# A change to a kernel

A Trainium2 kernel in Tile. Each change is traced through the code before it is run; then its result is given, and at the end why.

## The inputs

From the reference program:

~~~python
D_MODEL = 1024
BATCH = 1
SEQ = 1024
DEPTH = 1
DEC_BATCH = 8
DEC_SEQ = 16
PAST_LEN = 512
CHUNK = 64
EPS = 1e-6
SSD_HEADS = 16
SSD_HEAD_DIM = 64
D_SSM = SSD_HEADS * SSD_HEAD_DIM
SSD_GROUPS = 2
D_STATE = 128
CONV_W = 4
D_CONV = D_SSM + 2 * SSD_GROUPS * D_STATE
FOX_HEADS = 8
FOX_HEAD_DIM = 64
D_FOX = FOX_HEADS * FOX_HEAD_DIM
Q_BLOCK = 128
D_MIX = D_SSM + D_FOX
SPLIT_SIZES = (D_SSM, D_CONV, SSD_HEADS, D_FOX, D_FOX, D_FOX, FOX_HEADS)
D_IN_PROJ = sum(SPLIT_SIZES)
D_FF = 4 * D_MODEL
kernel_name = "hybrid_ssd_fox_streaming_step"
_first_inputs = setup_inputs
_narrow_inputs = setup_inputs
~~~

The reference program's inputs, by name, type and shape:

~~~text
x_prompt: float32 [1, 1024, 1024]
x_sample: float32 [8, 16, 1024]
cache_k: float32 [1, 8, 512, 8, 64]
cache_v: float32 [1, 8, 512, 8, 64]
cache_logf: float32 [1, 8, 512, 8]
state_ssm: float32 [1, 8, 16, 64, 128]
state_conv: float32 [1, 8, 3, 1536]
norm1_w: float32 [1, 1024]
w_in: float32 [1, 1024, 4120]
conv_w: float32 [1, 4, 1536]
conv_b: float32 [1, 1536]
dt_bias: float32 [1, 16]
A_log: float32 [1, 16]
D_skip: float32 [1, 16]
ssd_norm_w: float32 [1, 1024]
f_bias: float32 [1, 8]
q_norm_w: float32 [1, 64]
k_norm_w: float32 [1, 64]
w_out: float32 [1, 1536, 1024]
norm2_w: float32 [1, 1024]
w_up: float32 [1, 1024, 4096]
w_down: float32 [1, 4096, 1024]
~~~

## The kernel

This version passes the check below. Parts that the changes do not touch are left out, as marked.

~~~python
from contextlib import ExitStack, contextmanager
import concourse.bass as bass
import concourse.tile as tile
from concourse import mybir
F32 = mybir.dt.float32
BF16 = mybir.dt.bfloat16
F32R = mybir.dt.float32r
I32 = mybir.dt.int32
AF = mybir.ActivationFunctionType
ALU = mybir.AluOpType
AX = mybir.AxisListType
PSUM = bass.MemoryType.PSUM
DRAM = bass.MemoryType.DRAM
P = 128
D_MODEL = 1024
SEQ = 1024
NB = 8
TS = 16
PAST = 512
T = SEQ + NB * TS
NT = T // P
NTP = SEQ // P
TB = 384
NTB = T // TB
KD = D_MODEL // P
HS = 16
HF = 8
DF = 4096
EPS = 1e-6
NEG = -1e30
NS = 2
MS = 5
NX = 5
MA = 2
MB = 0
FS = 6.0
M1 = 7
GS = 1
GB = 2
MY = 2
SB = 4
XB = 1
UT = "dumc"
DT = "so"
class Parts:
    def __init__(self, hi, lo):
        self.hi, self.lo = hi, lo
    def __getitem__(self, i):
        part, k = i
        return self.hi[:, k] if part == 0 else self.lo[k // 2][:, k % 2]
class Trunk:
    def __init__(self, nc, tc, I, O):
        self.nc, self.tc, self.I, self.O = nc, tc, I, O
        self.n = 0
    def pool(self, name, bufs=1, side="left", space=None):
        kw = dict(name=name, bufs=bufs, reuse_waits="tile")
        if space is not None:
            kw["space"] = space
        else:
            kw["side"] = side
        g = self.tc.tile_pool(**kw)
        return g
    def t(self, pool, shape, dt, tag, bufs=None):
        self.n += 1
        kw = {} if bufs is None else {"bufs": bufs}
        return pool.tile(shape, dt, tag=tag, name=f"{tag}_{self.n}", **kw)
    def psum(self, tag):
        if tag == "t" and self.turn:
            tag = self.turn[0]
            self.turn = self.turn[::-1]
        return self.t(self.pp[tag], [P, 512], F32, tag)
    @contextmanager
    def later(self, by=1000000):
        self.tc.cur_priority += by
        try:
            yield
        finally:
            self.tc.cur_priority -= by
    def rsqrt(self, pool, v, out, n):
        nc = self.nc
        ti = self.t(pool, [P, n], I32, "rs_i")
        y = self.t(pool, [P, n], F32, "rs_y")
        a = self.t(pool, [P, n], F32, "rs_a")
        xh = self.t(pool, [P, n], F32, "rs_x")
        nc.vector.tensor_scalar(ti, v.bitcast(I32), 1, None, op0=ALU.logical_shift_right)
        nc.vector.tensor_scalar(y.bitcast(I32), ti, -1.0, float(0x5F3759DF), op0=ALU.mult, op1=ALU.add)
        nc.vector.tensor_scalar(xh, v, -0.5, None, op0=ALU.mult)
        for it in range(3):
            nc.vector.tensor_tensor(a, y, y, op=ALU.mult)
            nc.vector.tensor_tensor(a, a, xh, op=ALU.mult)
            nc.vector.scalar_tensor_tensor(out if it == 2 else y, a, 1.5, y, op0=ALU.add, op1=ALU.mult)
    def split(self, src, n, raw_pool, pool, tag, bufs, lo="v"):
        nc = self.nc
        raw = self.t(raw_pool, [P, n], F32, "wraw")
        nc.sync.dma_start(raw, src)
        w = self.t(pool, [P, 2, n], F32R, tag, bufs)
        nc.scalar.activation(w[:, 0, :], raw, AF.Copy)
        eng = nc.vector if lo == "v" else nc.gpsimd
        eng.tensor_tensor(w[:, 1, :], raw, w[:, 0, :].bitcast(F32), op=ALU.subtract)
        return w
    def mm(self, out, lhsT, rhs, start, stop):
        self.nc.tensor.matmul(out, lhsT, rhs, start=start, stop=stop)
    def consts(self):
        nc, I = self.nc, self.I
# ... lines 105 to 112 left out
        ones = c["ones"] = onesr.bitcast(F32)
        nc.scalar.activation(self.t(p, [P, 1], F32, "act"), ones[:, 0:1], AF.Copy)
        ident = c["ident"] = self.t(p, [P, P], F32, "ident")
        nc.gpsimd.affine_select(ident, ones, pattern=[[-1, P]], compare_op=ALU.is_equal,
                                fill=0.0, base=0, channel_multiplier=1)
# ... lines 118 to 126 left out
        nc.gpsimd.affine_select(tri, ones, pattern=[[1, P]], compare_op=ALU.is_ge,
                                fill=0.0, base=0, channel_multiplier=-1)
        sl = c["sl"] = self.t(p, [P, P], F32, "sl")
        nc.gpsimd.affine_select(sl, ones, pattern=[[-1, P]], compare_op=ALU.is_gt,
                                fill=0.0, base=0, channel_multiplier=1)
        bon = c["bon"] = self.t(self.cp, [P, P], F32, "bon")
        nc.gpsimd.affine_select(bon, ones, pattern=[[-TS, NB], [0, TS]], compare_op=ALU.is_ge,
                                fill=0.0, base=0, channel_multiplier=1)
# ... lines 135 to 139 left out
    def params(self):
        nc, I, cp = self.nc, self.I, self.cp
        nc.sync.dma_start(self.bias24, I["bias24"].partition_broadcast(P))
        self.dsk = self.t(cp, [P, 8], F32, "dsk")
        nc.sync.dma_start(self.dsk, I["dsk"])
        self.snw = self.t(cp, [P, 8], F32, "snw")
        nc.sync.dma_start(self.snw, I["snw"])
        nc.vector.tensor_scalar(self.snw, self.snw, 0.5, None, op0=ALU.mult)
        self.w2 = self.t(self.cp0, [P, KD], F32, "w2")
        nc.sync.dma_start(self.w2, I["n2w"])
    def hi_tile(self, tb, dt):
        return self.t(self.xa if tb == 0 else self.xp, [P, KD, TB], dt, f"xh{tb}", 1)
    def lo_tile(self, tb, i, dt):
        return self.t(self.xa if tb == 0 else self.xp, [P, 2, TB], dt, f"xl{tb}{i}", 1)
    def load_x(self, tb, pr):
        nc, I = self.nc, self.I
# ... lines 156 to 174 left out
        ps = self.psum("t")
# ... lines 176 to 180 left out
        self.rsqrt(pr, v, r, 3)
    def bcast_tok(self, pool, r, out, tag="t", dg=None):
        nc = self.nc
        rp = self.t(pool, [P, 2, 3], F32R, "rp", 1)
        nc.vector.tensor_copy(rp[:, 0], r)
        nc.vector.tensor_tensor(rp[:, 1], r, rp[:, 0].bitcast(F32), op=ALU.subtract)
        ps = self.psum(tag)
        for i in range(2):
            d = self.t(pool, [P, 3, P], F32R, "diag", 2) if dg is None else dg[i]
            nc.vector.tensor_tensor(d, self.c["ident"].unsqueeze(1).to_broadcast([P, 3, P]),
                                    rp[:, i].bitcast(F32).unsqueeze(2).to_broadcast([P, 3, P]), op=ALU.mult)
            self.mm(ps[:, :TB], self.c["onesr"], d.rearrange("p a b -> p (a b)"), i == 0, i == 1)
        nc.scalar.activation(out, ps[:, :TB], AF.Copy)
    def qkv(self):
        nc, I, O, c = self.nc, self.I, self.O, self.c
        dp = self.dp
# ... lines 197 to 295 left out
    def gates(self):
        nc, I, O, c = self.nc, self.I, self.O, self.c
        with self.pool("g1", 1) as p:
            N = NT * 24
# ... lines 300 to 323 left out
    def scans(self):
        nc, I, c = self.nc, self.I, self.c
        cp, dp = self.cp, self.dp
        with self.pool("sc1", 1) as p:
# ... lines 328 to 416 left out
            nc.sync.dma_start(self.nckTd, nT)
    def put_row(self, k, r, src):
        d = {"q1": self.QS, "k1": self.KS}.get(k)
        if d is None:
            d = self.rows[k][:, r, :, :]
        else:
            d = d[:, d.shape[1] - 4 + r, :].rearrange("h (i t) -> h i t", t=P)
        self.nc.sync.dma_start(d.rearrange("h i t -> i h t"), src)
    def product(self, ps, ws, xh):
        for k in range(KD):
            w = ws[k // 4]
            o = (k % 4) * P
            self.mm(ps[:, :TB], w[:, 0, o:o + P], xh[0, k], k == 0, False)
            self.mm(ps[:, :TB], w[:, 0, o:o + P], xh[1, k], False, False)
            self.mm(ps[:, :TB], w[:, 1, o:o + P], xh[0, k], False, k == KD - 1)
    def dense_in(self, order):
        nc, I, O, c = self.nc, self.I, self.O, self.c
        p = self.dtmp
        for cb in order:
# ... lines 436 to 472 left out
            yield 11.7
    def dense_z(self, tbs):
        nc, I = self.nc, self.I
        for cb in range(8):
# ... lines 477 to 492 left out
        for w, src in (("k", self.KS[2 * g + h]), ("q", self.QS[2 * g + h])):
# ... lines 494 to 508 left out
    def fox_max(self):
# ... lines 510 to 520 left out
        for g in range(4):
            for h in range(2):
                r = self.fox_operands(g, h, 1, p, 1)
                for bank in (((0, 0), (2, 0)), ((1, 0), (5, 1)), ((3, 0),), ((4, 0),), ((4, 1), (6, 1)),
# ... lines 525 to 528 left out
                    for i, a in bank:
                        W = (i + 1) * P
# ... lines 531 to 550 left out
        nc.vector.tensor_tensor(nm, m.unsqueeze(2).to_broadcast([P, 64, 2]), nm, op=ALU.subtract)
# ... lines 552 to 570 left out
    def fox_prompt(self):
# ... lines 572 to 574 left out
        for g in range(4):
# ... lines 576 to 599 left out
            for h in range(2):
                x, y = slice(64 * h, 64 * h + 64), slice(64 - 64 * h, 128 - 64 * h)
                r, v = ops[h], vs[h]
                for a in range(2):
                    o, li = ol[a][:, 0], ol[a][:, 1]
                    po = self.psum("mo"[a])
                    J = 4 * a + 4
# ... lines 607 to 639 left out
    def fox_sample(self):
        nc, I, c = self.nc, self.I, self.c
        p = self.fsp
        if True:
# ... lines 644 to 677 left out
            for b in range(NB):
# ... lines 679 to 684 left out
                D = self.t(p, [P, PAST + P], F32, "D")
# ... lines 686 to 730 left out
    def ssd_load(self, g, ch, sx, nb):
        nc, p = self.nc, self.sp
        acsT = self.acsTd.rearrange("(c h) t -> c h t", h=HS)
        M = self.t(p, [P, 8, P], F32, "M", 3)
        nc.sync.dma_start(M, acsT[ch, 8 * g:8 * g + 8, :].partition_broadcast(P))
        bt = self.t(p, [P, P], F32, "bt", 2)
        nc.sync.dma_start(bt, self.bcD[g][ch])
        ct = self.t(self.sps if sx else p, [P, P], F32, "ct" + sx, nb)
        nc.sync.dma_start(ct, self.bcD[2 + g][ch])
        x = self.t(p, [P, 4, P], F32, "x", 2)
        nc.sync.dma_start(x, self.xD[g][ch].rearrange("b p t -> p b t"))
        return M, bt, ct, x
    def ssd_diag(self, g, ch, sx, nb, st=None):
# ... lines 744 to 746 left out
        E = None
        if smp:
            E = self.t(self.sps, [P, 4, P], F32, "E" + sx, nb)
# ... lines 750 to 764 left out
        ps = self.psum("c")
# ... lines 766 to 771 left out
        nc.vector.tensor_tensor(M, M, cb.unsqueeze(1).to_broadcast([P, 8, P]), op=ALU.mult)
        ps = self.psum("t")
# ... lines 774 to 781 left out
        pd = self.psum("o")
# ... lines 783 to 796 left out
        nc, O, p = self.nc, self.O, self.sp
# ... lines 798 to 811 left out
    def ssd_sample(self):
        nc, I, O, c, p = self.nc, self.I, self.O, self.c, self.sps
        fl = lambda a: a.rearrange("p a b -> p (a b)")
        for g in range(2):
            y, ct, E, bk, xt = self.ssd_diag(g, NTP, "s", 1)
            D = self.t(self.dp, [NB, 4, TS, 640], F32, f"xbD{g}")
# ... lines 818 to 828 left out
            for q in range(2):
# ... lines 830 to 848 left out
                for i in range(4):
                    b = 4 * q + i
                    if b % 2 == 0:
                        S = self.t(p, [P, 640], F32R, "xb", XB)
# ... lines 853 to 866 left out
        tb, o = ch // 3, (ch % 3) * P
# ... lines 868 to 884 left out
        rv = self.t(p, [P, 6], F32, "rv", 1)
        v = self.t(p, [P, 6], F32, "v", 1)
        ps = self.psum(tag)
# ... lines 888 to 905 left out
    def out_ssd(self, tb):
        nc = self.nc
        mx = self.ms[tb]
        if tb == 1:
            x2 = Parts(self.hi_tile(0, F32), [self.lo_tile(0, i, F32) for i in range(4)])
            self.x2 = [None] + [[x2[part, k] for k in range(KD)] for part in range(2)]
        for m in range(KD):
            xx = self.t(self.dz, [P, TB], F32, "zr", 2) if tb == 0 else self.x2[tb][m]
            nc.sync.dma_start(xx, self.I["xT"][tb, :, m, :])
            ps = self.psum("d")
            for g in range(2):
# ... lines 917 to 924 left out
            if tb == 0:
                nc.scalar.dma_start(self.x2d[m], xx)
    def out_fox(self):
        nc = self.nc
        p = self.n2p
        n = 0
        mf = []
        for tb in range(NTB):
            tags = (("ka1", "kb1", "qa1"), ("qb1", "eh", "eh"), ("eh", "eh", "ol", "ol"))[tb]
            mf.append([])
            for k, tag in enumerate(tags):
                f = F32 if tag == "ol" else F32R
                m = self.t(self.fx2 if tag[1:] in ("a1", "b1") else self.fxp, [P, 2, 512], f, tag, {"eh": 4, "ol": 2}.get(tag, 1))
                m = m[:, :, 0:P if k == 3 else TB]
                src = self.mFd[k][tb][:, :, TB - P:TB] if k == 3 else self.mFd[k][tb]
                nc.sync.dma_start(m if tag == "ol" else m.bitcast(F32), src)
                mf[tb].append([(m.bitcast(F32R) if tag == "ol" else m, 0)])
        a, b = self.mo
        mf[0].append([(a[:, :, 0:TB], 0)])
        mf[1].append([(a[:, :, TB:512], 0), (b[:, :, 0:256], 128)])
        mf[2][3].insert(0, (b[:, :, 256:512], 0))
        mf[2][3][1] = (mf[2][3][1][0], 256)
        accs = [self.t(self.mtp, [P, TB], F32, f"rb{tb}", 1) for tb in range(2)]
        accs.append(self.t(self.mtp, [P, 2, TB], F32, "sq", 1)[:, 0])
        for m in range(KD):
            w = self.split(self.I["wof"][m], 512, self.wr, self.wp, "w", 4, "v")
            w2 = self.w2[:, m:m + 1]
            for tb in range(NTB):
                xx, xw, acc = self.x2[tb][m], self.xw[tb], accs[tb]
                if tb == 0:
                    nc.sync.dma_start(xx, self.x2d[m])
                ps = self.psum("dsducd"[n % 6])
                n += 1
                for k in range(4):
                    o = k * P
                    for i, (x, t) in enumerate(mf[tb][k]):
                        out = ps[:, t:t + x.shape[2]]
                        self.mm(out, w[:, 0, o:o + P], x[:, 0, :], k == 0, False)
                        self.mm(out, w[:, 0, o:o + P], x[:, 1, :], False, False)
                        self.mm(out, w[:, 1, o:o + P], x[:, 0, :], False, k == 3 and i == len(mf[tb][k]) - 1)
                nc.vector.tensor_tensor(xx, ps[:, :TB], xx, op=ALU.add)
                nc.scalar.activation(xw[:, 0, m, :], xx, AF.Copy, scale=w2)
                nc.vector.scalar_tensor_tensor(xw[:, 1, m, :], xx, w2, xw[:, 0, m, :].bitcast(F32),
                                               op0=ALU.mult, op1=ALU.subtract)
                if m == 0:
                    nc.scalar.activation(acc, xx, AF.Square)
                else:
                    sq = self.t(self.mtp, [P, 4, P], F32, "z", 2).rearrange("p a b -> p (a b)")[:, 0:TB]
                    nc.scalar.activation(sq, xx, AF.Square)
                    nc.gpsimd.tensor_tensor(acc, acc, sq, op=ALU.add)
        for tb in range(NTB):
            ps = self.psum("tos"[tb])
            for j in range(3):
                self.mm(ps[:, j:j + 1], accs[tb][:, j * P:(j + 1) * P], self.c["ones"][:, 0:1], True, True)
            v = self.t(p, [P, 3], F32, "n2v", 2)
            rv = self.t(p, [P, 3], F32, "n2r", 2)
            nc.vector.tensor_scalar(v, ps[:, 0:3], 1.0 / D_MODEL, EPS, op0=ALU.mult, op1=ALU.add)
            self.rsqrt(p, v, rv, 3)
            self.bcast_tok(p, rv, self.r2b[:, tb * TB:(tb + 1) * TB], "tos"[tb])
    def mlp(self):
        nc, I, O = self.nc, self.I, self.O
        NG = DF // 512
        wp, wr = self.wp, self.wr
        with self.pool("mh", 6) as hp, self.pool("mt", 2) as p:
            hid = {}
            def up(f):
                ws = [self.split(I["wu"][f, :, i * 512:(i + 1) * 512], 512, wr, wp, "w", 4) for i in range(2)]
                h = hid[f] = self.t(hp, [P, 2, T], F32R, "h")
                for tb in range(NTB):
                    ps = self.psum(UT[(3 * f + tb) % len(UT)])
                    xw = self.xw[tb]
                    for k in range(KD):
                        o = (k % 4) * P
                        w = ws[k // 4]
                        self.mm(ps[:, :TB], w[:, 0, o:o + P], xw[:, 0, k, :], k == 0, False)
                        self.mm(ps[:, :TB], w[:, 0, o:o + P], xw[:, 1, k, :], False, False)
                        self.mm(ps[:, :TB], w[:, 1, o:o + P], xw[:, 0, k, :], False, k == KD - 1)
                    ts = slice(tb * TB, (tb + 1) * TB)
                    r = self.t(p, [P, TB], F32, "r")
                    nc.vector.tensor_tensor(r, ps[:, :TB], self.r2b[:, ts], op=ALU.mult)
                    nc.vector.scalar_tensor_tensor(r, r, 0.0, r, op0=ALU.max, op1=ALU.mult)
                    nc.scalar.activation(h[:, 0, ts], r, AF.Copy)
                    nc.gpsimd.tensor_tensor(h[:, 1, ts], r, h[:, 0, ts].bitcast(F32), op=ALU.subtract)
            def down(g):
                for m in range(KD):
                    w = self.split(I["wd"][g, :, m * 512:(m + 1) * 512], 512, wr, wp, "w", 4)
                    for tb in range(NTB):
                        ts = slice(tb * TB, (tb + 1) * TB)
                        ps = self.psum(DT[(3 * m + tb) % len(DT)])
                        for k in range(4):
                            o = k * P
                            h = hid[4 * g + k]
                            self.mm(ps[:, :TB], w[:, 0, o:o + P], h[:, 0, ts], k == 0, False)
                            self.mm(ps[:, :TB], w[:, 0, o:o + P], h[:, 1, ts], False, False)
                            self.mm(ps[:, :TB], w[:, 1, o:o + P], h[:, 0, ts], False, k == 3)
                        xx = self.x2[tb][m]
                        nc.vector.tensor_tensor(xx, ps[:, :TB], xx, op=ALU.add)
                        if g == NG - 1:
                            nc.sync.dma_start(O["yT"][m * P:(m + 1) * P, ts], xx)
                for k in range(4):
                    del hid[4 * g + k]
            for f in range(4):
                up(f)
            for g in range(NG):
                if g + 1 < NG:
                    up(4 * g + 4)
                    up(4 * g + 5)
                down(g)
                if g + 1 < NG:
                    up(4 * g + 6)
                    up(4 * g + 7)
    def beside(self, a, b, n):
        for _ in a:
            for _ in range(n):
                next(b, None)
            yield
    def weave(self, dense, chain):
        for _ in chain:
            pass
        with self.later():
            for _ in dense:
                pass
    def build(self):
        nc, tc, I, O = self.nc, self.tc, self.I, self.O
        from itertools import chain
        with ExitStack() as es:
            self.cp0 = es.enter_context(self.pool("const0"))
            c1 = ExitStack()
            self.cp = cp = c1.enter_context(self.pool("const1", 1, "right"))
            self.dp = dp = es.enter_context(self.tc.tile_pool(name="dram", bufs=1, space=DRAM))
            pb = es.enter_context(self.pool("psb", 2, space=PSUM))
            s3, s12 = ExitStack(), ExitStack()
            pt = s3.enter_context(self.pool("pst", 1, space=PSUM))
            self.turn = "tc"
            pc = s12.enter_context(self.pool("psc", 2, space=PSUM))
            self.pp = {"d": pb, "t": pt, "c": pt, "s": pc, "o": pc}
            ld = lambda pl, nm, shape, src: (lambda t: (nc.sync.dma_start(t, src), t)[1])(self.t(pl, shape, F32, nm))
# ... lines 1062 to 1066 left out
            self.decs = self.t(cp, [P, NB, HS], F32, "decs")
            self.xD = [self.t(dp, [NT, 4, P, P], F32, f"xD{g}") for g in range(2)]
            self.zD = [[self.t(dp, [3, 4, P, P], F32, f"zD{g}{tb}") for tb in range(NTB)] for g in range(2)]
            self.bcD = [self.t(dp, [NT, P, P], F32, f"bcD{g}") for g in range(4)]
            self.x2d = [self.t(dp, [P, TB], F32, f"x2d{m}") for m in range(KD)]
            self.yD = [[self.t(dp, [P, 4, P], F32, f"yD{g}{ch}") for ch in range(NT)] for g in range(2)]
            self.ms, self.sq, self.mo = {}, {}, []
            self.mFd = [[self.t(dp, [P, 2, TB], F32, f"mFd{g}{tb}") for tb in range(NTB)] for g in range(4)]
            ws, xs = ExitStack(), ExitStack()
            self.wp = ws.enter_context(self.pool("w", 4, "right"))
            self.wr = ws.enter_context(self.pool("wr", 3, "right"))
            self.xa = ws.enter_context(self.pool("xa", 1, "right"))
            self.xp = xs.enter_context(self.pool("xh", 1, "right"))
            self.r1b = self.t(self.xp, [P, T], F32, "r1b")
            self.cF = self.t(cp, [P, NTP, HF], F32, "cF")
            self.nlc = self.t(cp, [P, NTP, HF], F32, "nlc")
            self.qkTd = self.t(dp, [P, 2, 4, P], F32, "qkTd")
# ... lines 1084 to 1149 left out
            def some_fox(step):
                while step > 0:
                    u = next(fp, None)
                    if u is None:
                        break
                    step -= u
# ... lines 1156 to 1163 left out
            with self.later():
                for tb in range(NTB):
                    self.out_ssd(tb)
            fr_.close()
            p4.close()
            xs.close()
            x2p = ws.enter_context(self.pool("x2", 1, "right"))
            x20 = self.t(x2p, [P, KD, TB], F32, "x20")
            self.x2[0] = [x20[:, k] for k in range(KD)]
            xwp = ws.enter_context(self.pool("xw", 1, "right"))
            self.xw = [self.t(xwp, [P, 2, KD, TB], F32R, f"xw{tb}") for tb in range(NTB)]
            self.r2b = self.t(xwp, [P, T], F32, "r2b")
            with self.pool("n2", 1) as self.n2p:
                with self.later():
                    self.out_fox()
            fx_.close()
            mt.close()
            with self.later():
                self.mlp()
            ws.close()
            c1.close()
            s3.close()
def layout(inp):
    import numpy as np
    g = {k: np.asarray(v) for k, v in inp.items()}
    a = {}
    x = np.concatenate([g["x_prompt"].reshape(SEQ, D_MODEL), g["x_sample"].reshape(NB * TS, D_MODEL)], 0)
    a["xT"] = x.T.reshape(KD, P, NTB, TB).transpose(2, 1, 0, 3)
    w = g["w_in"][0]
    oz, oc, od, oq, ok, ov, of = 0, 1024, 2560, 2576, 3088, 3600, 4112
    gs = []
    for i in range(4):
        cols = [w[:, o + i * P:o + (i + 1) * P] for o in (oq, ok, ov)]
        if i == 0:
            cols = [w[:, od:od + 16], w[:, of:of + 8]] + cols
        m = np.concatenate(cols, 1)
        gs.append(m.reshape(KD, P, -1).transpose(1, 0, 2).reshape(P, -1))
    a["wq0"] = gs[0]
    a["wq"] = np.stack(gs[1:])
    ch = w[:, :2560].reshape(KD, P, 20, P).transpose(2, 1, 0, 3)
    a["wch"] = ch.reshape(20, P, KD * P)
    a["n1w"] = g["norm1_w"][0].reshape(KD, P).T
    a["qkw"] = np.stack([g["q_norm_w"][0], g["k_norm_w"][0]])
    wo = g["w_out"][0].reshape(12, P, KD, P).transpose(2, 1, 0, 3)
    a["wof"] = wo[:, :, 8:].reshape(KD, P, -1)
    a["wos"] = wo[:, :, :8].reshape(KD, P, -1)
    a["wu"] = g["w_up"][0].reshape(KD, P, DF // P, P).transpose(2, 1, 0, 3).reshape(DF // P, P, -1)
    a["wd"] = g["w_down"][0].reshape(DF // 512, 4, P, KD, P).transpose(0, 2, 3, 1, 4).reshape(DF // 512, P, -1)
    a["n2w"] = g["norm2_w"][0].reshape(KD, P).T
    a["alog"] = g["A_log"][0]
    a["clf"] = g["cache_logf"][0].reshape(NB, 4, P, HF).transpose(2, 1, 0, 3).reshape(P, 4, NB * HF)
    a["ckT"] = g["cache_k"][0].reshape(NB, PAST, 4, P).transpose(0, 3, 2, 1)
    a["cv"] = g["cache_v"][0].reshape(NB, 4, P, 512).transpose(0, 2, 1, 3)
    a["ssT"] = g["state_ssm"][0].reshape(NB, 1024, P).transpose(0, 2, 1)
    a["sconv"] = g["state_conv"][0].reshape(NB, 3, 12, P).transpose(3, 2, 0, 1)
    a["cw"] = g["conv_w"][0].reshape(4, 12, P).transpose(2, 1, 0)
    a["cb"] = g["conv_b"][0].reshape(12, P).T
    a["dsk"] = np.repeat(g["D_skip"][0], 64).reshape(8, P).T
    a["snw"] = g["ssd_norm_w"][0].reshape(8, P).T
    a["bias24"] = np.concatenate([g["dt_bias"][0], g["f_bias"][0]])
    return {k: np.ascontiguousarray(v) for k, v in a.items()}
OUTS = {"yT": (D_MODEL, T), "kx": (NT, P, 512), "vx": (NT, P, 512), "lf": (P, NT, HF), "pssm": (P, 1024),
        "sssm": (NB, P, 1024), "pconv": (P, 12, 3), "sconv_o": (P, 12, NB, 3)}
def kernel(**inputs):
# ... lines 1228 to 1232 left out
    I = {k: nc.dram_tensor("in_" + k, v.shape, mybir.dt.from_np(v.dtype), kind="ExternalInput").ap()
         for k, v in arrays.items()}
    O = {k: nc.dram_tensor("out_" + k, s, F32, kind="ExternalOutput").ap() for k, s in OUTS.items()}
# ... lines 1236 to 1254 left out
~~~

## The check

Each version is built for the chip and then run in the instruction-level simulator with its race detector on. The run must end, and the outputs must be finite and agree with the reference within bounds. A version can fail by a data race, a semaphore race, a deadlock, NaN or inf, wrong values, a read of memory that it has not written, or a refusal by the build. The simulator fills memory that was never written with NaN and refuses most reads of bytes that still belong to an earlier tile. Tile gives a tile its slot at its first write; tiles of one tag take their slots in the order in which the code first writes them, while other ready work may be reordered; a deadlock over slots is found when the kernel is built.

## Change 1, to the kernel above

~~~diff
--- before.py
+++ after.py
@@ -40,8 +40,10 @@
 MY = 2
 SB = 4
 XB = 1
-UT = "dumc"
-DT = "so"
+NF = DF // 256
+TC = T // 4
+NC = 2
+ORDER = (1, 2, 5, 6, 7, 3, 4)
 class Parts:
     def __init__(self, hi, lo):
         self.hi, self.lo = hi, lo
@@ -907,7 +909,8 @@
         nc = self.nc
         mx = self.ms[tb]
         if tb == 1:
-            x2 = Parts(self.hi_tile(0, F32), [self.lo_tile(0, i, F32) for i in range(4)])
+            self.x21, self.x22 = self.hi_tile(0, F32), [self.lo_tile(0, i, F32) for i in range(4)]
+            x2 = Parts(self.x21, self.x22)
             self.x2 = [None] + [[x2[part, k] for k in range(KD)] for part in range(2)]
         for m in range(KD):
             xx = self.t(self.dz, [P, TB], F32, "zr", 2) if tb == 0 else self.x2[tb][m]
@@ -926,7 +929,6 @@
                 nc.scalar.dma_start(self.x2d[m], xx)
     def out_fox(self):
         nc = self.nc
-        p = self.n2p
         n = 0
         mf = []
         for tb in range(NTB):
@@ -946,93 +948,323 @@
         mf[2][3][1] = (mf[2][3][1][0], 256)
         accs = [self.t(self.mtp, [P, TB], F32, f"rb{tb}", 1) for tb in range(2)]
         accs.append(self.t(self.mtp, [P, 2, TB], F32, "sq", 1)[:, 0])
-        for m in range(KD):
-            w = self.split(self.I["wof"][m], 512, self.wr, self.wp, "w", 4, "v")
-            w2 = self.w2[:, m:m + 1]
-            for tb in range(NTB):
-                xx, xw, acc = self.x2[tb][m], self.xw[tb], accs[tb]
-                if tb == 0:
-                    nc.sync.dma_start(xx, self.x2d[m])
-                ps = self.psum("dsducd"[n % 6])
-                n += 1
-                for k in range(4):
-                    o = k * P
-                    for i, (x, t) in enumerate(mf[tb][k]):
-                        out = ps[:, t:t + x.shape[2]]
-                        self.mm(out, w[:, 0, o:o + P], x[:, 0, :], k == 0, False)
-                        self.mm(out, w[:, 0, o:o + P], x[:, 1, :], False, False)
-                        self.mm(out, w[:, 1, o:o + P], x[:, 0, :], False, k == 3 and i == len(mf[tb][k]) - 1)
-                nc.vector.tensor_tensor(xx, ps[:, :TB], xx, op=ALU.add)
-                nc.scalar.activation(xw[:, 0, m, :], xx, AF.Copy, scale=w2)
-                nc.vector.scalar_tensor_tensor(xw[:, 1, m, :], xx, w2, xw[:, 0, m, :].bitcast(F32),
-                                               op0=ALU.mult, op1=ALU.subtract)
-                if m == 0:
-                    nc.scalar.activation(acc, xx, AF.Square)
+        for tbs in ((0, 1), (2,)):
+            for m in range(KD):
+                w = self.split(self.I["wof"][m], 512, self.wr, self.wp, "w", 4, "v")
+                for tb in tbs:
+                    xx, acc = self.x2[tb][m], accs[tb]
+                    if tb == 0:
+                        nc.sync.dma_start(xx, self.x2d[m])
+                    ps = self.psum("dsducd"[n % 6])
+                    n += 1
+                    for k in range(4):
+                        o = k * P
+                        for i, (x, t) in enumerate(mf[tb][k]):
+                            out = ps[:, t:t + x.shape[2]]
+                            self.mm(out, w[:, 0, o:o + P], x[:, 0, :], k == 0, False)
+                            self.mm(out, w[:, 0, o:o + P], x[:, 1, :], False, False)
+                            self.mm(out, w[:, 1, o:o + P], x[:, 0, :], False, k == 3 and i == len(mf[tb][k]) - 1)
+                    with self.later(-1010000):
+                        r = self.t(self.mtp, [P, 4, P], F32, "my", 2).rearrange("p a b -> p (a b)")[:, 0:TB]
+                        nc.vector.tensor_tensor(r, ps[:, :TB], xx, op=ALU.add)
+                        nc.gpsimd.dma_start(self.x2r[m][:, tb * TB:(tb + 1) * TB], r)
+                        nc.scalar.activation(xx, r, AF.Copy, scale=self.w2[:, m:m + 1])
+                        if m == 0:
+                            nc.scalar.activation(acc, r, AF.Square)
+                        else:
+                            sq = self.t(self.mtp, [P, 4, P], F32, "z", 2).rearrange("p a b -> p (a b)")[:, 0:TB]
+                            nc.scalar.activation(sq, r, AF.Square)
+                            nc.vector.tensor_tensor(acc, acc, sq, op=ALU.add)
+            with self.later(-1010000):
+                self.norm2(tbs, accs)
+            if tbs[0] == 0:
+                self.XA = {i: self.block("A", i) for i in (1, 2, 3, 0)}
+                for i in (1, 2, 0, 3):
+                    self.operand("A", i, self.XA[i])
+    def norm2(self, tbs, accs):
+        nc, p = self.nc, self.mtp
+        N = 3 * len(tbs)
+        ps = self.psum("t" if N == 6 else "o")
+        for n, tb in enumerate(tbs):
+            for j in range(3):
+                self.mm(ps[:, 3 * n + j:3 * n + j + 1], accs[tb][:, j * P:(j + 1) * P], self.c["ones"][:, 0:1], True, True)
+        v = self.t(p, [P, 6], F32, "v", 1)[:, 0:N]
+        rv = self.t(p, [P, 6], F32, "rv", 1)[:, 0:N]
+        nc.vector.tensor_scalar(v, ps[:, 0:N], 1.0 / D_MODEL, EPS, op0=ALU.mult, op1=ALU.add)
+        self.rsqrt(p, v, rv, N)
+        for n, tb in enumerate(tbs):
+            rb = self.t(p, [P, TB], F32, f"rb{tb % 2}", 1)
+            self.bcast_tok(p, rv[:, 3 * n:3 * n + 3], rb, "omm"[tb],
+                           [self.t(p, [P, 4, P], F32R, x, 2)[:, 0:3] for x in ("z", "my")])
+            a, e = slice(0, TC), slice(TC, TB)
+            xs = self.x22 if tb == 2 else [(self.x20, self.x21)[tb][:, 2 * i:2 * i + 2] for i in range(4)]
+            for i in range(4):
+                nc.vector.tensor_tensor(xs[i][:, :, a], xs[i][:, :, a], rb[:, a].unsqueeze(1).to_broadcast([P, 2, TC]),
+                                        op=ALU.mult)
+            for i in range(4):
+                nc.vector.tensor_tensor(self.g3[:, 2 * i:2 * i + 2, (TB - TC) * tb:(TB - TC) * (tb + 1)], xs[i][:, :, e],
+                                        rb[:, e].unsqueeze(1).to_broadcast([P, 2, TB - TC]), op=ALU.mult)
+    def pieces(self, part, half, c):
+        if (part, c) == ("B", 0):
+            return [self.x22[2 * half + i][:, :, 0:TC] for i in range(2)]
+        x = {("A", 0): self.x20, ("A", 1): self.x21, ("B", 1): self.g3}[part, c]
+        return [x[:, 4 * half + 2 * i:4 * half + 2 * i + 2, 0:TC] for i in range(2)]
+    def block(self, part, i):
+        return self.t(self.xap if part == "A" else self.xbp, [P, 2, 4, TC], F32R, f"X{part}{i or 4}")
+    def operand(self, part, i, X):
+        nc = self.nc
+        b11, b12 = self.pieces(part, 0, 0), self.pieces(part, 0, 1)
+        b21, b22 = self.pieces(part, 1, 0), self.pieces(part, 1, 1)
+        src, minus = {1: (b11, None), 2: (b21, None), 0: (b12, None), 3: (b22, None),
+                      5: (b11, (b12, b11)), 6: (b11, (b22, b11)), 7: (b12, (b22, b12)), 4: (b21, (b21, b11))}[i]
+        for j in range(2):
+            if minus is not None:
+                nc.vector.tensor_tensor(src[j], minus[0][j], minus[1][j], op=ALU.subtract)
+            hi, lo = X[:, 0, 2 * j:2 * j + 2], X[:, 1, 2 * j:2 * j + 2]
+            nc.scalar.activation(hi, src[j], AF.Copy)
+            nc.vector.tensor_tensor(lo, src[j], hi.bitcast(F32), op=ALU.subtract)
+    def bank2(self):
+        return self.t(self.pd, [P, 2, 512], F32, "D", 4)
+    def raws(self, load, n):
+        a = {}
+        for ij, pool, tag in ((0, self.wr, "wraw"), (1, self.wr, "wraw"), (2, self.wr, "wraw"), (3, self.wr2, "a22")):
+            a[ij] = self.t(pool, [P, 512], F32, tag)[:, 0:n]
+            nc = self.nc
+            nc.sync.dma_start(a[ij], load(ij))
+        return a[0], a[1], a[2], a[3]
+    def parts(self, src, n):
+        nc = self.nc
+        w = self.t(self.wp, [P, 2, 512], F32R, "w", 4)
+        nc.scalar.activation(w[:, 0, 0:n], src, AF.Copy)
+        nc.vector.tensor_tensor(w[:, 1, 0:n], src, w[:, 0, 0:n].bitcast(F32), op=ALU.subtract)
+        return w
+    def weights(self, load, n):
+        a11, a12, a21, a22 = self.raws(load, n)
+        v = self.nc.vector
+        yield 1, self.parts(a11, n)
+        yield 2, self.parts(a12, n)
+        s1 = self.t(self.wr2, [P, 512], F32, "s1", 1)[:, 0:n]
+        v.tensor_tensor(s1, a21, a22, op=ALU.add)
+        yield 5, self.parts(s1, n)
+        s2 = self.t(self.wr2, [P, 512], F32, "s2", 1)[:, 0:n]
+        v.tensor_tensor(s2, s1, a11, op=ALU.subtract)
+        yield 6, self.parts(s2, n)
+        v.tensor_tensor(a21, a11, a21, op=ALU.subtract)
+        yield 7, self.parts(a21, n)
+        v.tensor_tensor(a12, a12, s2, op=ALU.subtract)
+        yield 3, self.parts(a12, n)
+        yield 4, self.parts(a22, n)
+    def strassen(self, load, nk, rhs, ev, after=None):
+        for i, w in self.weights(load, nk * P):
+            ps = self.bank2()
+            for part in range(2):
+                for k in range(nk):
+                    hi, lo = rhs(i, part, k)
+                    o = slice(k * P, (k + 1) * P)
+                    out = ps[:, part, 0:TC]
+                    self.mm(out, w[:, 0, o], hi, k == 0, False)
+                    self.mm(out, w[:, 0, o], lo, False, False)
+                    self.mm(out, w[:, 1, o], hi, False, k == nk - 1)
+            ev(i, ps[:, :, 0:TC])
+            if after is not None:
+                after(i)
+    def squared(self, h):
+        nc = self.nc
+        nc.scalar.activation(h, h, AF.Relu)
+        nc.scalar.activation(h, h, AF.Square)
+    def hidden_out(self, f, hb, ts, n):
+        nc = self.nc
+        put = lambda slot, x: nc.gpsimd.dma_start(self.Hd[f][:, slot], x)
+        sub = lambda o, a, b: nc.vector.tensor_tensor(o, a, b, op=ALU.subtract)
+        H = lambda b: hb[:, b]
+        if n == 0:
+            put(0, H(0))
+        elif n == 3:
+            put(2, H(3))
+        elif n == 1:
+            sub(ts[0], H(1), H(0))
+            put(3, ts[0])
+            sub(ts[1], H(3), ts[0])
+            put(4, ts[1])
+            sub(ts[2], H(3), H(1))
+            put(5, ts[2])
+        else:
+            put(1, H(2))
+            sub(ts[3], H(2), ts[1])
+            put(6, ts[3])
+    def up_plain(self, f, A, B):
+        nc, I = self.nc, self.I
+        hb = self.t(self.xbp, [P, 4, 2, TC], F32, "XB7")
+        if f == 0:
+            ts = self.t(self.xbp, [P, 4, 2, TC], F32, "XB6")
+        else:
+            ts = self.t(self.xa, [P, 4, 2, TB], F32, "xh0", 1)[:, :, :, 0:TC]
+        a = [self.parts(x, 512) for x in self.raws(lambda ij: I["wu"][f, ij], 512)]
+        for part, X in enumerate((A, B)):
+            for n, (row, col) in enumerate(((0, 0), (0, 1), (1, 1), (1, 0))):
+                if n % 2 == 0:
+                    banks = self.bank2()
+                ps = banks[:, n % 2, 0:TC]
+                for half in range(2):
+                    w, x = a[2 * row + half], X[((1, 2), (0, 3))[col][half]]
+                    for k in range(4):
+                        o = slice(k * P, (k + 1) * P)
+                        self.mm(ps, w[:, 0, o], x[:, 0, k], half == 0 and k == 0, False)
+                        self.mm(ps, w[:, 0, o], x[:, 1, k], False, False)
+                        self.mm(ps, w[:, 1, o], x[:, 0, k], False, half == 1 and k == 3)
+                h = hb[:, 2 * row + col, part]
+                nc.scalar.activation(h, ps, AF.Relu)
+                nc.scalar.activation(h, h, AF.Square)
+        for n in (0, 3, 1, 2):
+            self.hidden_out(f, hb, [ts[:, j] for j in range(4)], n)
+    def up(self, f):
+        nc, I = self.nc, self.I
+        if f % 2 == 0:
+            hb = self.t(self.x2p, [P, 4, 2, TB], F32, "x20")[:, :, :, 0:TC]
+        else:
+            hb = self.t(self.xa, [P, 4, 2, TB], F32, "xh0", 1)[:, :, :, 0:TC]
+        ts = [self.lo_tile(0, j, F32)[:, :, 0:TC] for j in range(4)]
+        add = lambda o, a, b: nc.vector.tensor_tensor(o, a, b, op=ALU.add)
+        h = [hb[:, b] for b in range(4)]
+        def done(n):
+            self.squared(h[n])
+            self.hidden_out(f, hb, ts, n)
+        def ev(i, ps):
+            if i == 1:
+                nc.scalar.activation(h[0], ps, AF.Copy)
+                nc.scalar.activation(h[1], ps, AF.Copy)
+            elif i == 2:
+                add(h[0], ps, h[0])
+                done(0)
+            elif i == 5:
+                nc.scalar.activation(h[3], ps, AF.Copy)
+            elif i == 6:
+                add(h[1], ps, h[1])
+            elif i == 7:
+                add(h[2], ps, h[1])
+                add(h[1], h[1], h[3])
+                add(h[3], h[3], h[2])
+                done(3)
+            elif i == 3:
+                add(h[1], ps, h[1])
+                done(1)
+            else:
+                add(h[2], ps, h[2])
+                done(2)
+        def rhs(i, part, k):
+            x = (self.XA, self.XB)[part][i]
+            return x[:, 0, k], x[:, 1, k]
+        self.strassen(lambda ij: I["wu"][f, ij], 4, rhs, ev)
+    def mlp(self):
+        XA, XB = self.XA, {}
+        self.XB = XB
+        for i in (1, 2, 0, 3):
+            XB[i] = self.block("B", i)
+            self.operand("B", i, XB[i])
+        self.up_plain(0, XA, XB)
+        for i in (5, 6, 7):
+            XA[i] = self.block("A", i)
+            self.operand("A", i, XA[i])
+        self.up_plain(1, XA, XB)
+        XA[4] = self.block("A", 4)
+        self.operand("A", 4, XA[4])
+        for i in (5, 6, 7, 4):
+            XB[i] = self.block("B", i)
+            self.operand("B", i, XB[i])
+        for f in range(NC, NF):
+            self.up(f)
+    def hidden(self, f, i):
+        n = 7 * (f % 4) + ORDER.index(i)
+        n = (0, 1, 14, 15, 2, 3, 16, 17, 8, 9, 26, 27, 10, 11, 24, 25, 12, 13, 22, 23, 4, 5, 18, 19, 6, 7, 20, 21)[n]
+        h = self.hs[f, i] = self.H[n]()
+        self.nc.gpsimd.dma_start(h[:, 1].bitcast(F32), self.Hd[f][:, (1, 2, 3, 5, 6, 7, 4).index(i)])
+    def hidden_parts(self, f, i):
+        nc = self.nc
+        h = self.hs[f, i]
+        raw = h[:, 1].bitcast(F32)
+        nc.scalar.activation(h[:, 0], raw, AF.Copy)
+        nc.vector.tensor_tensor(h[:, 1], raw, h[:, 0].bitcast(F32), op=ALU.subtract)
+    def yrows(self, q, x):
+        y = self.y[q]
+        for r in range(2):
+            v = x(2 * q + r).rearrange("p (b t) -> p b t", t=TB)
+            for c, d, o in ((0, v[:, 0, 0:TC], y[:, r, 0, 0]), (0, v[:, 2, 0:TC], y[:, r, 0, 1]),
+                            (1, v[:, 1, 0:TC], y[:, r, 1, 0]),
+                            (1, v[:, :, TC:TB], y[:, r, 1, 1].rearrange("p (b t) -> p b t", t=TB - TC))):
+                yield r, c, d, o
+    def load_y(self, q):
+        for r, c, d, o in self.yrows(q, lambda m: self.x2r[m]):
+            self.nc.sync.dma_start(o, d)
+    def down(self, q, fs, first, last, after):
+        nc, O = self.nc, self.O
+        y, a2 = self.y[q], self.a2[q]
+        add = lambda o, a: nc.vector.tensor_tensor(o, a, o, op=ALU.add)
+        two = lambda a: a.unsqueeze(1).to_broadcast([P, 2, 2, TC])
+        def out(r0, c0):
+            if last:
+                for r, c, d, o in self.yrows(q, lambda m: O["yT"][m * P:(m + 1) * P, :]):
+                    if (r, c) == (r0, c0):
+                        nc.sync.dma_start(d, o)
+        def ev(i, ps):
+            if i == 1:
+                add(y[:, 0, 0], ps)
+                if first:
+                    nc.scalar.activation(a2, ps, AF.Copy)
                 else:
-                    sq = self.t(self.mtp, [P, 4, P], F32, "z", 2).rearrange("p a b -> p (a b)")[:, 0:TB]
-                    nc.scalar.activation(sq, xx, AF.Square)
-                    nc.gpsimd.tensor_tensor(acc, acc, sq, op=ALU.add)
-        for tb in range(NTB):
-            ps = self.psum("tos"[tb])
-            for j in range(3):
-                self.mm(ps[:, j:j + 1], accs[tb][:, j * P:(j + 1) * P], self.c["ones"][:, 0:1], True, True)
-            v = self.t(p, [P, 3], F32, "n2v", 2)
-            rv = self.t(p, [P, 3], F32, "n2r", 2)
-            nc.vector.tensor_scalar(v, ps[:, 0:3], 1.0 / D_MODEL, EPS, op0=ALU.mult, op1=ALU.add)
-            self.rsqrt(p, v, rv, 3)
-            self.bcast_tok(p, rv, self.r2b[:, tb * TB:(tb + 1) * TB], "tos"[tb])
-    def mlp(self):
-        nc, I, O = self.nc, self.I, self.O
-        NG = DF // 512
-        wp, wr = self.wp, self.wr
-        with self.pool("mh", 6) as hp, self.pool("mt", 2) as p:
-            hid = {}
-            def up(f):
-                ws = [self.split(I["wu"][f, :, i * 512:(i + 1) * 512], 512, wr, wp, "w", 4) for i in range(2)]
-                h = hid[f] = self.t(hp, [P, 2, T], F32R, "h")
-                for tb in range(NTB):
-                    ps = self.psum(UT[(3 * f + tb) % len(UT)])
-                    xw = self.xw[tb]
-                    for k in range(KD):
-                        o = (k % 4) * P
-                        w = ws[k // 4]
-                        self.mm(ps[:, :TB], w[:, 0, o:o + P], xw[:, 0, k, :], k == 0, False)
-                        self.mm(ps[:, :TB], w[:, 0, o:o + P], xw[:, 1, k, :], False, False)
-                        self.mm(ps[:, :TB], w[:, 1, o:o + P], xw[:, 0, k, :], False, k == KD - 1)
-                    ts = slice(tb * TB, (tb + 1) * TB)
-                    r = self.t(p, [P, TB], F32, "r")
-                    nc.vector.tensor_tensor(r, ps[:, :TB], self.r2b[:, ts], op=ALU.mult)
-                    nc.vector.scalar_tensor_tensor(r, r, 0.0, r, op0=ALU.max, op1=ALU.mult)
-                    nc.scalar.activation(h[:, 0, ts], r, AF.Copy)
-                    nc.gpsimd.tensor_tensor(h[:, 1, ts], r, h[:, 0, ts].bitcast(F32), op=ALU.subtract)
-            def down(g):
-                for m in range(KD):
-                    w = self.split(I["wd"][g, :, m * 512:(m + 1) * 512], 512, wr, wp, "w", 4)
-                    for tb in range(NTB):
-                        ts = slice(tb * TB, (tb + 1) * TB)
-                        ps = self.psum(DT[(3 * m + tb) % len(DT)])
-                        for k in range(4):
-                            o = k * P
-                            h = hid[4 * g + k]
-                            self.mm(ps[:, :TB], w[:, 0, o:o + P], h[:, 0, ts], k == 0, False)
-                            self.mm(ps[:, :TB], w[:, 0, o:o + P], h[:, 1, ts], False, False)
-                            self.mm(ps[:, :TB], w[:, 1, o:o + P], h[:, 0, ts], False, k == 3)
-                        xx = self.x2[tb][m]
-                        nc.vector.tensor_tensor(xx, ps[:, :TB], xx, op=ALU.add)
-                        if g == NG - 1:
-                            nc.sync.dma_start(O["yT"][m * P:(m + 1) * P, ts], xx)
-                for k in range(4):
-                    del hid[4 * g + k]
-            for f in range(4):
-                up(f)
-            for g in range(NG):
-                if g + 1 < NG:
-                    up(4 * g + 4)
-                    up(4 * g + 5)
-                down(g)
-                if g + 1 < NG:
-                    up(4 * g + 6)
-                    up(4 * g + 7)
+                    add(a2, ps)
+            elif i == 2:
+                add(y[:, 0, 0], ps)
+                out(0, 0)
+            elif i == 5:
+                add(y[:, :, 1], two(ps))
+            elif i == 6:
+                add(a2, ps)
+                if last:
+                    add(y[:, 0, 1], a2)
+                    add(y[:, 1], two(a2))
+            elif i == 7:
+                add(y[:, 1], two(ps))
+                out(1, 1)
+            elif i == 3:
+                add(y[:, 0, 1], ps)
+                out(0, 1)
+            else:
+                add(y[:, 1, 0], ps)
+                out(1, 0)
+        def rhs(i, part, k):
+            h = self.hs[fs[k], i]
+            return h[:, 0, part], h[:, 1, part]
+        ks = slice(fs[0] * P, (fs[-1] + 1) * P)
+        self.strassen(lambda ij: self.I["wd"][q, ij, :, ks], len(fs), rhs, ev, after)
+    def mlp_down(self):
+        self.hs = {}
+        steps = [(0, 0, 1), (1, 0, 2), (2, 0, 3), (3, 0, 3), (0, 2, 4), (1, 3, 5), (2, 4, 6), (3, 4, 7), (0, 5, 8), (1, 6, 9),
+                 (2, 7, 10), (3, 8, 11), (0, 9, 12), (1, 10, 13), (2, 11, 13), (3, 12, 15), (0, 13, 15), (1, 14, 15), (2, 14, 15)]
+        end = {f: n for n, (q, a, b) in enumerate(steps) for f in range(a, b + 1)}
+        self.load_y(0)
+        for f in range(4):
+            for i in ORDER:
+                self.hidden(f, i)
+        for i in ORDER:
+            for f in range(2):
+                self.hidden_parts(f, i)
+        coming = [(f, i) for f in (2, 3) for i in ORDER]
+        wait = []
+        for n, (q, a, b) in enumerate(steps):
+            if n < 3:
+                self.load_y(n + 1)
+            def after(i):
+                wait.append([])
+                for f in range(NF - 4):
+                    if end[f] == n:
+                        self.hidden(f + 4, i)
+                        wait[-1].append((f + 4, i))
+                if len(wait) > 4:
+                    coming.extend(wait.pop(0))
+                for _ in range(2 if len(coming) > 7 else 1):
+                    if coming:
+                        self.hidden_parts(*coming.pop(0))
+            self.down(q, list(range(a, b + 1)), n < 4, b == NF - 1, after)
     def beside(self, a, b, n):
         for _ in a:
             for _ in range(n):
@@ -1050,10 +1282,10 @@
         with ExitStack() as es:
             self.cp0 = es.enter_context(self.pool("const0"))
             c1 = ExitStack()
-            self.cp = cp = c1.enter_context(self.pool("const1", 1, "right"))
+            self.cp = cp = c1.enter_context(self.pool("const1", 1))
             self.dp = dp = es.enter_context(self.tc.tile_pool(name="dram", bufs=1, space=DRAM))
-            pb = es.enter_context(self.pool("psb", 2, space=PSUM))
-            s3, s12 = ExitStack(), ExitStack()
+            sb, s3, s12 = ExitStack(), ExitStack(), ExitStack()
+            pb = sb.enter_context(self.pool("psb", 2, space=PSUM))
             pt = s3.enter_context(self.pool("pst", 1, space=PSUM))
             self.turn = "tc"
             pc = s12.enter_context(self.pool("psc", 2, space=PSUM))
@@ -1068,14 +1300,16 @@
             self.xD = [self.t(dp, [NT, 4, P, P], F32, f"xD{g}") for g in range(2)]
             self.zD = [[self.t(dp, [3, 4, P, P], F32, f"zD{g}{tb}") for tb in range(NTB)] for g in range(2)]
             self.bcD = [self.t(dp, [NT, P, P], F32, f"bcD{g}") for g in range(4)]
+            self.x2r = [self.t(dp, [P, T], F32, f"x2r{m}") for m in range(KD)]
+            self.Hd = [self.t(dp, [P, 7, 2, TC], F32, f"Hd{f}") for f in range(NF)]
             self.x2d = [self.t(dp, [P, TB], F32, f"x2d{m}") for m in range(KD)]
             self.yD = [[self.t(dp, [P, 4, P], F32, f"yD{g}{ch}") for ch in range(NT)] for g in range(2)]
             self.ms, self.sq, self.mo = {}, {}, []
             self.mFd = [[self.t(dp, [P, 2, TB], F32, f"mFd{g}{tb}") for tb in range(NTB)] for g in range(4)]
-            ws, xs = ExitStack(), ExitStack()
+            ws, xas, xs = ExitStack(), ExitStack(), ExitStack()
             self.wp = ws.enter_context(self.pool("w", 4, "right"))
             self.wr = ws.enter_context(self.pool("wr", 3, "right"))
-            self.xa = ws.enter_context(self.pool("xa", 1, "right"))
+            self.xa = xas.enter_context(self.pool("xa", 1, "right"))
             self.xp = xs.enter_context(self.pool("xh", 1, "right"))
             self.r1b = self.t(self.xp, [P, T], F32, "r1b")
             self.cF = self.t(cp, [P, NTP, HF], F32, "cF")
@@ -1167,22 +1401,42 @@
             fr_.close()
             p4.close()
             xs.close()
-            x2p = ws.enter_context(self.pool("x2", 1, "right"))
-            x20 = self.t(x2p, [P, KD, TB], F32, "x20")
-            self.x2[0] = [x20[:, k] for k in range(KD)]
-            xwp = ws.enter_context(self.pool("xw", 1, "right"))
-            self.xw = [self.t(xwp, [P, 2, KD, TB], F32R, f"xw{tb}") for tb in range(NTB)]
-            self.r2b = self.t(xwp, [P, T], F32, "r2b")
-            with self.pool("n2", 1) as self.n2p:
-                with self.later():
-                    self.out_fox()
+            self.x2p = xas.enter_context(self.pool("x2", 1, "right"))
+            self.x20 = self.t(self.x2p, [P, KD, TB], F32, "x20")
+            self.x2[0] = [self.x20[:, k] for k in range(KD)]
+            self.g3 = self.t(self.x2p, [P, KD, TC], F32, "g3")
+            xo, xb = ExitStack(), ExitStack()
+            self.xap = xo.enter_context(self.pool("XA", 1, "right"))
+            with self.later():
+                self.out_fox()
             fx_.close()
             mt.close()
+            c1.close()
+            s3.close()
+            sb.close()
+            self.pd = es.enter_context(self.pool("psD", 4, space=PSUM))
+            self.wr2 = es.enter_context(self.pool("wr2", 2))
+            self.xbp = xb.enter_context(self.pool("XB", 1))
             with self.later():
                 self.mlp()
+            xb.close()
+            xo.close()
+            xas.close()
+            yp = xo.enter_context(self.pool("Y", 1, "right"))
+            self.y, self.a2 = {}, {}
+            for q, a in ((3, 3), (2, 2), (None, 1), (1, 0), (0, None)):
+                if q is not None:
+                    self.y[q] = self.t(yp, [P, 2, 2, 2, TC], F32, f"y{q}")
+                if a is not None:
+                    self.a2[a] = self.t(yp, [P, 2, TC], F32, f"a2{a}")
+            hr = xo.enter_context(self.pool("HR", 1, "right"))
+            hl = xb.enter_context(self.pool("HL", 1))
+            self.H = [lambda n=n: self.t(hr if n < 14 else hl, [P, 2, 2, TC], F32R, f"H{n}") for n in range(28)]
+            with self.later():
+                self.mlp_down()
+            xb.close()
+            xo.close()
             ws.close()
-            c1.close()
-            s3.close()
 def layout(inp):
     import numpy as np
     g = {k: np.asarray(v) for k, v in inp.items()}
@@ -1207,8 +1461,8 @@
     wo = g["w_out"][0].reshape(12, P, KD, P).transpose(2, 1, 0, 3)
     a["wof"] = wo[:, :, 8:].reshape(KD, P, -1)
     a["wos"] = wo[:, :, :8].reshape(KD, P, -1)
-    a["wu"] = g["w_up"][0].reshape(KD, P, DF // P, P).transpose(2, 1, 0, 3).reshape(DF // P, P, -1)
-    a["wd"] = g["w_down"][0].reshape(DF // 512, 4, P, KD, P).transpose(0, 2, 3, 1, 4).reshape(DF // 512, P, -1)
+    a["wu"] = g["w_up"][0].reshape(2, 4, P, 2, NF, P).transpose(4, 3, 0, 2, 1, 5).reshape(NF, 4, P, 512)
+    a["wd"] = g["w_down"][0].reshape(2, NF, P, 4, 2, P).transpose(3, 4, 0, 2, 1, 5).reshape(4, 4, P, NF * P)
     a["n2w"] = g["norm2_w"][0].reshape(KD, P).T
     a["alog"] = g["A_log"][0]
     a["clf"] = g["cache_logf"][0].reshape(NB, 4, P, HF).transpose(2, 1, 0, 3).reshape(P, 4, NB * HF)
~~~

### Trace

1. The diff, in order.
 - Constants: `UT`, `DT` go. `NF` = 4096/256 = 16, `TC` = 1152/4 = 288, `NC` = 2, and `ORDER` = (1, 2, 5, 6, 7, 3, 4).
 - `out_ssd`: keeps the tiles as `x21` (tag `xh0`) and `x22` (tags `xl00`..`xl03`).
 - `out_fox`: two passes, `(0, 1)` then `(2,)`; saves rows to DRAM `x2r`, scales `xx` by `w2`, calls `norm2`, builds A operands.
 - `norm2`, `pieces`, `block`, `operand`: tags `rb0`/`rb1`, `v`, `rv`, `z`, `my`, `g3`, `XA1`..`XA7`, `XB1`..`XB7`.
 - `bank2`, `raws`, `parts`, `weights`, `strassen`: PSUM tag `D` with 4 slots of two banks; tags `wraw`, `a22`, `s1`, `s2`, `w`.
 - `up_plain`, `up`, `hidden_out`: write DRAM `Hd[f]`, seven slots each.
 - `hidden`, `hidden_parts`, `down`, `mlp_down`: tags `H0`..`H27`, `y*`, `a2*`, a queue `coming` and a delay list `wait`.
 - `build`: `const1` moves left; PSUM pools close before `psD`. `layout`: new `wu`, `wd`.

2. Do the seven products make the right matrix product? `operand` gives 5: b12−b11 in place in b11; 6: b22−that; 7: b22−b12; 4: b21−(operand 6). `weights` gives s1 = a21+a22, s2 = s1−a11, a11−a21, a12−s2. In `up`, after 7, h[2] = p1+p6+p7, h[1] = p1+p6+p5, h[3] = p5+h[2]; then 3 is added to h[1] and 4 to h[2]. Operand 4 carries the opposite sign to the usual form, so adding is right. The algebra holds.

3. Do the layouts agree? `wu` becomes (f, output half, input half, p, k, c), so `ij` = 2·row + half, as `a[2 * row + half]` reads it. `wd` becomes (q, i, j, p, f, c), and output row block 2q+i matches `yrows`. `hidden_out` puts operands 1,2,3,5,6,7,4 in slots 0..6, matching `(1, 2, 3, 5, 6, 7, 4).index(i)`.

4. Are the reused tags safe in `norm2` and `mlp`? `rb0` is first an accumulator, read by the matmuls on `accs[tb]` before `bcast_tok` writes its successor. `XA4` holds operand 0 until `up_plain(1, XA, XB)` has read it; `self.block("A", 4)` comes after. The `xh0` tile of `up_plain(1)` follows operand A 7, the last reader of `x21`. `up(2)` takes `x20` after operand A 4, and the `xl0j` tiles follow operand B 4. Each new tile follows the last reader of the old one in code order.

5. PSUM: `bank2` is [P, 2, 512] fp32 = 4096 bytes, two banks; four slots take all 8. Printed closes are `s3.close()` and `sb.close()`; the close of `s12` and the remapped tags lie in omitted lines of `build`. Each matmul writes 288 columns inside one bank, and each vector instruction takes one PSUM input. The PSUM page of the Trainium skill allows that one.

6. SBUF during `mlp`: 14 blocks × 9216 = 129024; `x20` and `g3` 21504; `xa` 24576; `w` 16384; `wraw` 6144; `wr2` 8192. Sum 205824 against about 208 KiB usable, leaving about 7,000 for `const0`. In `mlp_down`: y 36864, a2 9216, 28 × 4608 = 129024, plus 30720 = 205824 again. `const0` is largely in omitted lines, so the total cannot be formed. No refusal is shown.

7. Is the step table complete? q0 takes 0–1, 2–4, 5–8, 9–12, 13–15; q1 0–2, 3–5, 6–9, 10–13, 14–15; q2 0–3, 4–6, 7–10, 11–13, 14–15; q3 four fours. All sixteen f appear once per q. Then `end` is: f0, f1 → step 3; f2 → 4; f3 → 5; f4 → 7.

8. Is `hidden_parts(f, i)` always traced before the matmul that reads `hs[f, i]`? `hidden` only loads the raw values into `h[:, 1]`; the hi half `h[:, 0]` is written solely by `nc.scalar.activation(h[:, 0], raw, AF.Copy)` in `hidden_parts`. In `strassen`, `after(i)` follows the matmuls of product i. Number the calls of `after` c = 7·step + position.
 Start: `coming` has 14 entries for f = 2, 3. Calls c0..c3 pop two each (14, 12, 10, 8), c4..c6 one each; 3 remain. Step 1 needs f2: all seven gone by c3. Step 2 needs f3: the last is popped at c9, before c14. These trips are sound.

9. Step 3 (c21..c27): each call does `self.hidden(f + 4, i)` for f = 0, 1 and appends [(4,i), (5,i)]. `if len(wait) > 4` keeps four lists, so the list of call c reaches `coming` at c+4. From empty:
 - c25: gains (4,1),(5,1); length 2, pops (4,1).
 - c26: gains i=2; length 3, pops (5,1).
 - c27: gains i=5; length 4, pops (4,2).
 - c28: gains i=6; length 5, pops (5,2).
 - c29: gains i=7; length 6, pops (4,5).
 - c30: gains i=3; length 7, pops (5,5).
 - c31: gains i=4; length 8, pops (4,6) and (5,6).

10. Step 4 is `(0, 2, 4)`, so `fs` = [2, 3, 4] and products need (4, i). Product 1 (c28): (4,1) ready since c25. Product 2 (c29): (4,2) since c27. Product 5 (c30): (4,5) since c29. Product 6 is position 3, whose matmuls precede call c31: (4,6) is popped only at c31. Does the threshold help at c30? Length is 7 and `len(coming) > 7` is false, so one pop only. Could another line split it earlier? The opening loop covers `range(2)`, f = 0 and 1 only. Nothing does.

11. Thus `self.mm(out, w[:, 0, o], hi, ...)` with k = 2 reads `hs[4, 6][:, 0]` before any traced write of that half. The tile got its slot from the load into `h[:, 1]`; its first half still holds the bytes of `hs[0, 6]`, because both map to one `H` tag. Dependencies follow code order, so the later write waits for this read rather than preceding it. The order is fixed in Python and does not vary by schedule. The second half would be the raw, unsubtracted value besides.

12. Remaining places, briefly: `load_y` for q is traced before `down` of q; `a2[q]` is written at product 1 when `first` (n < 4). `x2r` and `Hd` are filled before `mlp_down`. Loading through `h[:, 1].bitcast(F32)` has the form of `m.bitcast(F32)` in `out_fox`, and a DMA with float32 on both sides is no cast.

13. Weighing: the unknown `const0` space is only possible. The read in step 11 is certain on every schedule. The forecast is a refused read of bytes of the earlier `H` tile, at product 6 of the fifth `down` step.

Verdict before the run: it reads memory that it has not written, or goes out of bounds (chance of passing: 4 in 100).

### Result

The version read memory that it had not written, or went out of bounds.

~~~text
RuntimeError: Attempt to read data for sbuf tensor H15_2515_15241 (id: 1789) accessed memory that's potentially conflicting with
  - H15_2410_14442 (line 68, 
~~~

## Trying a fix

Steps 9 to 11 found this. Entry 3 of the table in `hidden` is 15, so `H15_2515` is `hs[4, 6]` and `H15_2410` is `hs[0, 6]`; the message is cut after line 68. The repair must pop (4, 6) by c30; a lower backlog threshold does so.

~~~diff
--- before.py
+++ after.py
@@ -1262,5 +1262,5 @@
                 if len(wait) > 4:
                     coming.extend(wait.pop(0))
-                for _ in range(2 if len(coming) > 7 else 1):
+                for _ in range(2 if len(coming) > 2 else 1):
                     if coming:
                         self.hidden_parts(*coming.pop(0))
~~~

From c26 to c31 the queue holds three entries and two are popped, so each (4, i) is split in the call where it arrives, two calls before its deadline. A single leftover then travels through steps 4 and 5, and the queue drains in step 6. Files 8 to 15 arrive one per call and leave at once. No tile is added, so space is unchanged. The remaining risk is a later fault in `down` or the outputs that the refused read hid. Chance of passing: 90 in 100.

The patched version passed the check.

The run bears out the cause: with the threshold at 2 every operand tile is split before a product reads it, and all outputs pass; the patched version was not run on a chip. The patch cures the fault and adds no wait of its own. It gives up the slower drain at backlogs of 3 to 7, in the opening trips too. Serving f = 4 ahead of f = 5 in `coming` would be another place to mend.

## Why change 1 failed

The rule is that a tile's contents are what earlier traced instructions wrote: Tile derives dependencies from code order and cannot move a read behind a later-traced write. The refusal of bytes that still belong to an earlier tile is the checker's. Before the change `up` wrote both halves of `h` itself, and `down` read them later in code, with no queue between. By the code, a chip would be harmed too, with stale hi values and a raw lo operand; that was not run.

The trace in hindsight. The forecast was right. Steps 8 to 11 decided it: the queue counts, the pop at call 31 and the shared `H` tag all hold. Step 6 left `const0` open and step 5 left the close of `s12` open, both resting on omitted lines. The patched version leaves those lines unchanged and passed, so neither causes a refusal. The trace named no second certain fault, and the run showed none.

To carry over. Where a software queue with a delay and a drain rate prepares tiles for later products, run the queue by hand past the first refill and compare each entry's pop with the product that reads it, since the prefilled first trips, and even the first recycled tiles, can be sound while a later one is late.
